# A change to a kernel

A Trainium2 kernel in raw Bass. Each change is traced through the code before it is run; then its result is given, and at the end why.

## The inputs

From the reference program:

~~~python
D_MODEL = 1024
BATCH = 1
SEQ = 512
DEPTH = 1
DEC_BATCH = 1
DEC_SEQ = 1024
PAST_LEN = 128
D_MIX = D_MODEL
A_WIDTH = D_MIX // 2
B_WIDTH = D_MIX - A_WIDTH
CHUNK = 128
A_HEADS = 4
A_HEAD_DIM = A_WIDTH // A_HEADS
POOL_WINDOWS = (2, 4, 8, 16)
B_GROUPS = len(POOL_WINDOWS)
B_GROUP_DIM = B_WIDTH // B_GROUPS
N_GROUPS = 4
EXPERTS_PER_GROUP = 8
N_EXPERTS = N_GROUPS * EXPERTS_PER_GROUP
TOP_K = 2
D_EXPERT = D_MODEL // 2
ROW_BLOCK = 128
N_MOD = 6
LN_EPS = 1e-5
ALPHA = (2.0 * DEPTH) ** 0.25
BETA = (8.0 * DEPTH) ** -0.25
kernel_name = "hybrid_sgu_pool_hmoe_encoder"
_drawn_inputs = setup_inputs
def setup_inputs(seed: int = 0) -> dict:
    key = jax.random.key(seed)
    ks = jax.random.split(key, 26)
    L = DEPTH
    def nrm(k, shape, s):
        return jax.random.normal(k, shape, jnp.float32) * s
    return {
        "x_prompt": nrm(ks[0], (BATCH, SEQ, D_MODEL), 1.0),
        "x_sample": nrm(ks[1], (DEC_BATCH, DEC_SEQ, D_MODEL), 1.0),
        "c_prompt": nrm(ks[2], (BATCH, D_MODEL), 1.0),
        "c_sample": nrm(ks[3], (DEC_BATCH, D_MODEL), 1.0),
        "w_ada": nrm(ks[4], (L, D_MODEL, N_MOD * D_MODEL), D_MODEL ** -0.5),
        "b_ada": nrm(ks[5], (L, N_MOD * D_MODEL), 0.02),
        "w_in": nrm(ks[6], (L, D_MODEL, 2 * A_WIDTH + B_WIDTH), D_MODEL ** -0.5),
        "v_norm_g": 1.0 + nrm(ks[7], (L, A_WIDTH), 0.02),
        "v_norm_b": nrm(ks[8], (L, A_WIDTH), 0.02),
        "w_spatial": nrm(ks[9], (L, A_HEADS, CHUNK, CHUNK), CHUNK ** -0.5),
        "b_spatial": 1.0 + nrm(ks[10], (L, A_HEADS, CHUNK), 0.1),
        "w_pool": nrm(ks[11], (L, B_GROUPS, B_GROUP_DIM, B_GROUP_DIM), B_GROUP_DIM ** -0.5),
        "pool_scale": 1.0 + nrm(ks[12], (L, B_WIDTH), 0.1),
        "w_out": nrm(ks[13], (L, D_MIX, D_MODEL), BETA * D_MIX ** -0.5),
        "ln1_g": 1.0 + nrm(ks[14], (L, D_MODEL), 0.02),
        "ln1_b": nrm(ks[15], (L, D_MODEL), 0.02),
        "w_route_group": nrm(ks[16], (L, D_MODEL, N_GROUPS), D_MODEL ** -0.5),
        "b_route_group": nrm(ks[17], (L, N_GROUPS), 0.01),
        "w_route_expert": nrm(ks[18], (L, D_MODEL, N_EXPERTS), D_MODEL ** -0.5),
        "b_route_expert": nrm(ks[19], (L, N_GROUPS, EXPERTS_PER_GROUP), 0.01),
        "w_gate_up": nrm(ks[20], (L, N_EXPERTS, D_MODEL, 2 * D_EXPERT), D_MODEL ** -0.5),
        "w_down": nrm(ks[21], (L, N_EXPERTS, D_EXPERT, D_MODEL), BETA * D_EXPERT ** -0.5),
        "ln2_g": 1.0 + nrm(ks[22], (L, D_MODEL), 0.02),
        "ln2_b": nrm(ks[23], (L, D_MODEL), 0.02),
    }
def setup_inputs(seed=0):
    import zlib
    import numpy as np
    out = dict(_drawn_inputs(seed))
    spreads = {}
    factors = {'v_norm_g': 5.944,
     'v_norm_b': 8.0,
     'b_route_group': 20.694,
     'b_route_expert': 13.566,
     'ln2_g': 7.961,
     'ln2_b': 8.214,
     'b_spatial': 3.036,
     'pool_scale': 2.76}
    for name, (base, spread) in spreads.items():
        noise = np.random.default_rng([zlib.crc32(name.encode()), seed]).standard_normal(out[name].shape)
        drawn = base * np.exp(spread * noise) if base else spread * noise
        out[name] = __import__('jax').numpy.asarray(drawn.astype(out[name].dtype))
    for name, factor in factors.items():
        out[name] = (out[name] * factor).astype(out[name].dtype)
    return out
~~~

## The kernel

This version passes the check below. Parts that the changes do not touch are left out, as marked.

~~~python
from contextlib import ExitStack
import concourse.bass as bass
from concourse import mybir
F32 = mybir.dt.float32
F32R = mybir.dt.float32r
I32 = mybir.dt.int32
ACT = mybir.ActivationFunctionType
ALU = mybir.AluOpType
AX = mybir.AxisListType
P = 128
D = 1024
KD = D // P
SEQS = (512, 1024)
T = sum(SEQS)
NT = T // P
SEQ_TILES = ((0, SEQS[0] // P), (SEQS[0] // P, NT))
AW = D // 2
HEADS = 4
WINDOWS = (2, 4, 8, 16)
NG = 4
EPG = 8
NE = NG * EPG
DE = D // 2
KE = DE // P
NMOD = 6
EPS = 1e-5
ALPHA = 2.0 ** 0.25
PAIRS = 2 * T
MAXBLK = (PAIRS + NE * P) // P
# ... lines 30 to 40 stand in the diff
    def done(self, ins):
        ins.then_inc(self.sem, 1)
        self.n += 1
    def sync(self):
        self.eng.wait_ge(self.sem, self.base + self.n)
# ... lines 46 to 48 left out
    def enter(self, i, per):
        self.start = self.base + self.n
        self.per = per
        self.base, self.n = self.start + i * per, 0
    def leave(self, count):
        assert self.n == self.per, (self.n, self.per)
        self.base, self.n = self.start + count * self.per, 0
def encoder(nc, ins, outs):
    ctx = ExitStack()
    with ctx:
        names = []
        def sem(name):
            names.append(name)
            return ctx.enter_context(nc.semaphore(name))
        base = (nc.sbuf_base + 63) // 64 * 64
        top = nc.sbuf_usable_end
        class Region:
            def __init__(self, start):
                self.at = start
            def take(self, name, shape, dt=F32):
                n = 4
                for s in shape[1:]:
                    n *= s
                t = nc.alloc_sbuf_tensor_at(name, list(shape), dt, offset=self.at)
                self.at += (n + 31) // 32 * 32
                assert self.at <= top, (name, self.at - top)
                return t
# ... lines 76 to 80 left out
        win_h = r.take("win_h", [P, KD, 3 * AW], F32R)
        win_l = r.take("win_l", [P, KD, 3 * AW], F32R)
        r = Region(W0)
# ... lines 84 to 86 left out
        r = Region(W0)
        gu_raw = r.take("gu_raw", [P, GU_SLOTS, 2, D])
        gu_h = r.take("gu_h", [P, GU_SLOTS, 2, D], F32R)
        dn_raw = r.take("dn_raw", [P, DN_SLOTS, 2, D])
        assert r.at <= C0
# ... lines 92 to 99 stand in the diff
        x1 = r.take("x1", [P, NT, D])
        r = Region(C0)
        router_w = r.take("router_w", [P, KD, NG + NE])
        router_b = r.take("router_b", [P, NG + NE])
        C1 = r.at
        TOP0 = top // 32 * 32 - 3744
        r = Region(TOP0)
        logits = r.take("logits", [P, NT, NG + NE])
# ... lines 108 to 111 left out
        KEPT0 = r.at
        ident = r.take("ident", [P, P])
        half_neg = r.take("half_neg", [P, 1])
        r = Region(C1)
# ... lines 116 to 118 left out
        w_spT = r.take("w_spT", [P, HEADS, P])
        b_sp = r.take("b_sp", [P, HEADS])
        w_pool = r.take("w_pool", [P, len(WINDOWS), P])
        pool_s = r.take("pool_s", [P, len(WINDOWS)])
# ... lines 123 to 133 stand in the diff
        p_sb = [r.take(f"p_sb{s}", [P, AW]) for s in range(2)]
        p_old = r.take("p_old", [P, AW])
        pooledT = r.take("pooledT", [P, len(WINDOWS), P])
        v_stat = r.take("v_stat", [P, 6])
# ... lines 138 to 149 stand in the diff
        xr = r.take("xr", [P, D])
        res = r.take("res", [P, D])
# ... lines 152 to 177 left out
        both = r.take("both", [P, NT, NE])
# ... lines 179 to 184 left out
        before = r.take("before", [P, NT + 1, NE])
# ... lines 186 to 226 left out
        ps = [ctx.enter_context(nc.psum_tensor(f"bank{b}", [P, 512], F32)) for b in range(8)]
        mod_d = nc.dram_tensor("mod_rows", (2, NMOD * D), F32).ap()
# ... lines 229 to 231 left out
        x_in = (ins["x_prompt"][0], ins["x_sample"][0])
        y_out = (outs[0][0], outs[1][0])
        def x_rows(q, t):
            return x_in[q][bass.ds((t - SEQ_TILES[q][0]) * P, P), :]
        def bcast(row, n):
            return row.to_broadcast([P, n])
        w_ada = ins["w_ada"][0].rearrange("(k p) n -> p k n", p=P)
        w_in = ins["w_in"][0].rearrange("(k p) n -> p k n", p=P)
        w_out = ins["w_out"][0].rearrange("(k p) n -> p k n", p=P)
# ... lines 241 to 247 stand in the diff
            " v_normed u_made u_gelu p_made p_kept p_copied s_made a_ready aT_made aT_copied pooled"
            " pooled_copied b_made b_copied"
# ... lines 250 to 256 left out
            " y_idx y_scattered"
            " last_loaded y_loaded_0 y_loaded_1 x1_loaded_0 x1_loaded_1 y_summed f_taken f_var f_rstd f_shift f_gained f_ready"
# ... lines 259 to 265 stand in the diff
        gu_loaded = [sem(f"gu_loaded{c}") for c in range(4)]
        dn_loaded = [sem(f"dn_loaded{c}") for c in range(2)]
        def gu_slot(buf, e, c):
            n = (4 * e + c) % GU_SLOTS
            return buf[:, n, :, :] if isinstance(n, int) else buf[:, bass.ds(n, 1), :, :].rearrange("p a k n -> p (a k) n")
# ... lines 271 to 322 stand in the diff
                elif k == 0:
                    sp.wait_ge(S["p_made"], NT)
# ... lines 325 to 327 left out
            def load_mod2(q):
                for dst, m in ((g1b, 2), (sc2b, 4), (sh2b, 3)):
                    sp.dma_start(dst[:], bcast(mod_d[q:q + 1, m * D:(m + 1) * D], D)).then_inc(S["mod2_loaded"], 16)
            sp.dma_start(ln_g[:], bcast(ins["ln1_g"], D)).then_inc(S["mod2_loaded"], 16)
            sp.dma_start(ln_b[:], bcast(ins["ln1_b"], D)).then_inc(S["mod2_loaded"], 16)
            load_mod2(0)
            def second(t, q, first=False):
                if not first:
                    sp.wait_ge(S["res_ready"], t)
                sp.dma_start(xr[:], x_rows(q, t)).then_inc(S["xr_loaded"], 16)
# ... lines 338 to 353 left out
            def load_gu(e, c):
# ... lines 355 to 358 left out
                src = w_gu[e, :, 2 * c:2 * c + 2, :] if isinstance(e, int) else w_gu[bass.ds(e, 1), :, 2 * c:2 * c + 2, :].rearrange("a p k n -> p (a k) n")
                sp.dma_start(gu_slot(gu_raw, e, c), src).then_inc(gu_loaded[c], 16)
            def load_dn(e, c):
# ... lines 362 to 365 left out
                src = w_dn[e, :, 2 * c:2 * c + 2, :] if isinstance(e, int) else w_dn[bass.ds(e, 1), :, 2 * c:2 * c + 2, :].rearrange("a p k n -> p (a k) n")
                sp.dma_start(dn_slot(dn_raw, e, c), src).then_inc(dn_loaded[c], 16)
# ... lines 368 to 399 left out
            for dst, src in ((g2b[0], mod_d[0:1, 5 * D:6 * D]), (g2b[1], mod_d[1:2, 5 * D:6 * D]),
                             (ln2_g, ins["ln2_g"]), (ln2_b, ins["ln2_b"])):
                sp.dma_start(dst[:], bcast(src, D)).then_inc(S["last_loaded"], 16)
# ... lines 403 to 419 left out
        def _(pool):
# ... lines 421 to 423 left out
            nc.gpsimd.affine_select(out=ident[:], in_=ident[:], compare_op=ALU.not_equal, fill=1.0, base=0,
                                    pattern=[[-1, P]], channel_multiplier=1).then_inc(S["ident_made"], 1)
# ... lines 426 to 429 left out
            for g, w in enumerate(WINDOWS):
                h = w // 2
                for b, shift in [(bands[:, v, g, :], 0) for v in range(3)] + [(band_prev[:, g, :], -P), (band_next[:, g, :], P)]:
                    st.done(nc.gpsimd.affine_select(out=b, in_=b, compare_op=ALU.is_ge, fill=0.0, base=shift + h,
                                                    pattern=[[-1, P]], channel_multiplier=1))
# ... lines 435 to 468 stand in the diff
                pool.wait_ge(S["x1_ready"], t + 1)
# ... lines 470 to 472 left out
                st.done(nc.gpsimd.tensor_tensor(h2[:], x1[:, t, :] if isinstance(t, int) else x1[:, bass.ds(t, 1), :].rearrange("p a n -> p (a n)"), sc2b[:], ALU.mult))
                st.sync()
                nc.gpsimd.tensor_tensor(h2[:], h2[:], sh2b[:], ALU.add).then_inc(S["h2_ready"], 1)
            def plus_one(n):
                pool.wait_ge(S["mod2_loaded"], 16 * n)
                st.done(nc.gpsimd.tensor_scalar(sc2b[:], sc2b[:], 1.0, None, ALU.add))
# ... lines 479 to 544 left out
            def f_add(i, s):
# ... lines 546 to 548 left out
                nc.gpsimd.tensor_tensor(fin[s][:], r2[s][:], ln2_b[:], ALU.add).then_inc(S["f_ready"], 1)
# ... lines 550 to 555 left out
            with pool.Fori(1, NT // 2 - 1) as i:
# ... lines 557 to 559 left out
            for s in range(2):
                pool.wait_ge(S["f_gained"], NT - 1 + s)
                pool.wait_ge(S[f"f_stored_{s}"], 16 * (NT // 2 - 1))
                nc.gpsimd.tensor_tensor(fin[s][:], r2[s][:], ln2_b[:], ALU.add).then_inc(S["f_ready"], 1)
        @block.scalar
        def _(act):
            act.wait_ge(S["c_loaded"], 32)
# ... lines 567 to 584 stand in the diff
                    act.wait_ge(S["s_made"], t)
                nc.scalar.activation(v_sb[:], ps[2][:], ACT.Gelu_apprx_tanh).then_inc(S["v_gelu"], 1)
                if nxt:
                    high_x(t + 1, 1 - s)
                act.wait_ge(S["u_made"], t + 1)
                if not (isinstance(t, int) and t == 0):
                    act.wait_ge(S["a_ready"], t)
                nc.scalar.activation(u_sb[:], ps[3][:], ACT.Gelu_apprx_tanh).then_inc(S["u_gelu"], 1)
                if prev:
                    copy_aT(t - 1)
                act.wait_ge(S["p_made"], t + 1)
                if not (isinstance(t, int) and t < 2):
                    act.wait_ge(S["p_kept"], t - 1)
                nc.scalar.activation(p_sb[s][:], ps[4][:], ACT.Copy).then_inc(S["p_copied"], 1)
            def copy_aT(t):
                act.wait_ge(S["aT_made"], t + 1)
                dst = z2T[:, t, 0:4, :] if isinstance(t, int) else z2T[:, bass.ds(t, 1), 0:4, :].rearrange("p a k m -> p (a k) m")
                nc.scalar.activation(dst, ps[6][:].rearrange("p (k m) -> p k m", k=4), ACT.Copy).then_inc(S["aT_copied"], 1)
            high_x(0, 0)
            z_tile(0, 0, True, False)
            z_tile(1, 1, True, True)
            with act.Fori(1, NT // 2 - 1) as i:
                for s in range(2):
                    z_tile(2 * i + s, s, True, True)
            z_tile(NT - 2, 0, True, True)
            z_tile(NT - 1, 1, False, True)
            copy_aT(NT - 1)
# ... lines 612 to 617 stand in the diff
                    act.wait_ge(S["mix_made"], t - 1)
                src = z2T[:, t, :, :] if isinstance(t, int) else z2T[:, bass.ds(t, 1), :, :].rearrange("p a k m -> p (a k) m")
                nc.scalar.activation(z2_h[s][:], src, ACT.Copy).then_inc(S["z2_h_made"], 1)
            def normalise(t):
                act.wait_ge(S["shift_ready"], t + 1)
                nc.scalar.activation(res[:], res[:], ACT.Identity, scale=rstd[:, 0:1], bias=nmr[:, 0:1]).then_inc(S["res_normed"], 1)
# ... lines 624 to 650 left out
            def high_gu(e, c):
                act.wait_ge(gu_loaded[c], 16 * (e + 1))
                nc.scalar.activation(gu_slot(gu_h, e, c), gu_slot(gu_raw, e, c), ACT.Copy).then_inc(S["gu_split_h"], 1)
            def high_dn(e, c):
                act.wait_ge(dn_loaded[c], 16 * (e + 1))
                nc.scalar.activation(dn_slot(dn_h, e, c), dn_slot(dn_raw, e, c), ACT.Copy).then_inc(S["dn_split_h"], 1)
# ... lines 657 to 661 left out
            def high_aT(i):
                act.wait_ge(S["aT_e_made"], i + 1)
                nc.scalar.activation(aT_h[:], ps[4][:].rearrange("p (k m) -> p k m", k=KE), ACT.Copy).then_inc(S["aT_h_made"], 1)
# ... lines 665 to 708 left out
            def f_norm(t, s):
                act.wait_ge(S["f_shift"], t + 1)
                nc.scalar.activation(r2[s][:], r2[s][:], ACT.Identity, scale=rstd2[s][:, 0:1], bias=nmr2[s][:, 0:1]).then_inc(S["f_scaled"], 1)
            def store_y(t, s, q):
                act.wait_ge(S["f_ready"], t + 1)
                nc.scalar.dma_start(y_out[q][bass.ds((t - SEQ_TILES[q][0]) * P, P), :], fin[s][:]).then_inc(S[f"f_stored_{s}"], 16)
            f_norm(0, 0)
            f_norm(1, 1)
            for q, (lo, hi) in enumerate(SEQ_TILES):
                last = hi if hi < NT else NT - 2
                with act.Fori(lo // 2, last // 2) as i:
# ... lines 720 to 726 left out
        @block.vector
# ... lines 728 to 733 stand in the diff
                st.done(nv.tensor_scalar(bands[:, 0, g, :], band_prev[:, 0, :], float(h), float(w), ALU.add, ALU.min))
                st.done(nv.tensor_scalar(bands[:, 2, g, :], band_prev[:, 0, :], -1.0, float(P + h), ALU.mult, ALU.add))
# ... lines 736 to 743 left out
            for g, w in enumerate(WINDOWS):
# ... lines 745 to 747 left out
            dve.wait_ge(S["ident_made"], 1)
# ... lines 749 to 770 stand in the diff
                nv.tensor_tensor(dst, ps[6][:].rearrange("p (k m) -> p k m", k=4),
                                 pool_s[:, :, None].to_broadcast([P, 4, P]), ALU.mult).then_inc(S["b_copied"], 1)
            def pooled_copy(t):
                dve.wait_ge(S["pooled"], t + 1)
# ... lines 775 to 781 stand in the diff
                dve.wait_ge(S["v_gelu"], t + 1)
                st.done(nv.bn_stats(v_stat[:], v_sb[:]))
                st.sync_apart()
# ... lines 785 to 790 stand in the diff
                st.done(nv.tensor_tensor(v_sb[:], v_sb[:], vg[:], ALU.mult))
                st.sync()
                nv.tensor_tensor(v_sb[:], v_sb[:], vb[:], ALU.add).then_inc(S["v_normed"], 1)
                if nxt:
# ... lines 795 to 800 stand in the diff
                    dve.wait_ge(S["aT_made"], t)
                for h in range(HEADS):
                    c = slice(h * P, (h + 1) * P)
                    last = nv.scalar_tensor_tensor(a_sb[:, c], ps[5][:, c], b_sp[:, h:h + 1], u_sb[:, c], ALU.add, ALU.mult)
                last.then_inc(S["a_ready"], 1)
# ... lines 806 to 818 stand in the diff
            pooled_copy(NT - 1)
            b_out(NT - 1)
            for k in range(KD):
                dve.wait_ge(S["wout_h_made"], k + 1)
                nv.tensor_tensor(wout_l[:, k, :], wout_raw[k % 4][:], wout_h[:, k, :].bitcast(F32), ALU.subtract).then_inc(S["wout_l_made"], 1)
            def low_z(t, s):
                dve.wait_ge(S["z2_h_made"], t + 1)
                src = z2T[:, t, :, :] if isinstance(t, int) else z2T[:, bass.ds(t, 1), :, :].rearrange("p a k m -> p (a k) m")
                nv.tensor_tensor(z2_l[s][:], src, z2_h[s][:].bitcast(F32), ALU.subtract).then_inc(S["z2_l_made"], 1)
            def second(t, s):
# ... lines 829 to 836 left out
                nv.scalar_tensor_tensor(res[:], xr[:], ALPHA, res[:], ALU.mult, ALU.add).then_inc(S["res_ready"], 1)
# ... lines 838 to 843 left out
                nv.tensor_scalar(mv[:, 1:2], mv[:, 1:2], EPS, None, ALU.add).then_inc(S["var_ready"], 1)
                dve.wait_ge(S["rstd_ready"], t + 1)
                nv.scalar_tensor_tensor(nmr[:], mv[:, 0:1], -1.0, rstd[:], ALU.mult, ALU.mult).then_inc(S["shift_ready"], 1)
            def x1_out(t):
# ... lines 848 to 850 left out
                dst = x1[:, t, :] if isinstance(t, int) else x1[:, bass.ds(t, 1), :].rearrange("p a n -> p (a n)")
                nv.tensor_tensor(dst, res[:], ln_b[:], ALU.add).then_inc(S["x1_ready"], 1)
            def logits_out(t):
                dve.wait_ge(S["logit_made"], t + 1)
                dst = logits[:, t, :] if isinstance(t, int) else logits[:, bass.ds(t, 1), :].rearrange("p a n -> p (a n)")
                nv.tensor_tensor(dst, ps[6][:, 0:NG + NE], router_b[:], ALU.add).then_inc(S["logit_read"], 1)
# ... lines 857 to 871 left out
            with dve.Fori(2, NT // 2 - 1) as i:
                st.enter(i - 2, 2 * 6)
                for s in range(2):
                    norm_tile(2 * i + s, s)
            st.leave(NT // 2 - 3)
            norm_tile(NT - 2, 0, nxt=False)
            norm_tile(NT - 1, 1, nxt=False)
            logits_out(NT - 2)
# ... lines 880 to 888 stand in the diff
                step(nv.tensor_reduce(em[:], tmp, AX.X, ALU.max))
                step(nv.tensor_tensor(dst, tmp, em[:, :, None].to_broadcast([P, NT, n]), ALU.is_equal))
            step(nv.tensor_reduce(gmax[:], G, AX.X, ALU.max))
            nv.tensor_tensor(g_a[:], G, gmax[:, :, None].to_broadcast([P, NT, NG]), ALU.subtract).then_inc(S["g_shifted"], 1)
            first_max(g_b[:], g_b[:], gmax, G, NG)
            step(nv.tensor_scalar(g_b[:], g_b[:], -1.0, FAR, ALU.add, ALU.mult))
            step(nv.tensor_tensor(e2[:].rearrange("p t (g e) -> p t g e", g=NG), E.rearrange("p t (g e) -> p t g e", g=NG),
                                  g_b[:, :, :, None].to_broadcast([P, NT, NG, EPG]), ALU.add))
            step(nv.tensor_reduce(v1[:], e2[:], AX.X, ALU.max))
            first_max(oh[0][:], e_t[:], v1, e2[:], NE)
            step(nv.scalar_tensor_tensor(e2[:], oh[0][:], -2 * FAR, e2[:], ALU.mult, ALU.add))
            step(nv.tensor_reduce(v2[:], e2[:], AX.X, ALU.max))
            first_max(oh[1][:], e_t[:], v2, e2[:], NE)
            nv.tensor_tensor(both[:], oh[0][:], oh[1][:], ALU.add).then_inc(S["sel_ready"], 1)
            nv.tensor_tensor(v2[:], v2[:], v1[:], ALU.subtract).then_inc(S["top_diff"], 1)
# ... lines 904 to 969 left out
            def low_gu(e, c):
                dve.wait_ge(S["gu_split_h"], 4 * e + c + 1)
                nv.tensor_tensor(gu_slot(gu_l, e, c), gu_slot(gu_raw, e, c), gu_slot(gu_h, e, c).bitcast(F32), ALU.subtract).then_inc(S["gu_split_l"], 1)
            def low_dn(e, c):
                dve.wait_ge(S["dn_split_h"], 2 * e + c + 1)
                nv.tensor_tensor(dn_slot(dn_l, e, c), dn_slot(dn_raw, e, c), dn_slot(dn_h, e, c).bitcast(F32), ALU.subtract).then_inc(S["dn_split_l"], 1)
            def gate(i):
# ... lines 977 to 979 left out
                nv.tensor_tensor(act_a[:], ps[1][:], act_s[:], ALU.mult).then_inc(S["act_ready"], 1)
            def low_aT(i):
                dve.wait_ge(S["aT_h_made"], i + 1)
                nv.tensor_tensor(aT_l[:], ps[4][:].rearrange("p (k m) -> p k m", k=KE), aT_h[:].bitcast(F32), ALU.subtract).then_inc(S["aT_l_made"], 1)
# ... lines 984 to 1015 left out
            def f_sum(i, s, q):
# ... lines 1017 to 1025 left out
                nv.scalar_tensor_tensor(r2[s][:], x1t[s][:], ALPHA, r2[s][:], ALU.mult, ALU.add).then_inc(S["f_taken"], 1)
# ... lines 1027 to 1032 left out
                nv.tensor_scalar(mv2[s][:, 1:2], mv2[s][:, 1:2], EPS, None, ALU.add).then_inc(S["f_var"], 1)
            def f_gain(t, s):
                dve.wait_ge(S["f_scaled"], t + 1)
                nv.tensor_tensor(r2[s][:], r2[s][:], ln2_g[:], ALU.mult).then_inc(S["f_gained"], 1)
            def f_offset(t, s):
                dve.wait_ge(S["f_rstd"], t + 1)
                nv.scalar_tensor_tensor(nmr2[s][:], mv2[s][:, 0:1], -1.0, rstd2[s][:], ALU.mult, ALU.mult).then_inc(S["f_shift"], 1)
# ... lines 1040 to 1044 left out
            for q, (lo, hi) in enumerate(((1, SEQ_TILES[0][1] // 2), (SEQ_TILES[1][0] // 2, NT // 2))):
# ... lines 1046 to 1051 left out
                st.leave(hi - lo)
            f_gain(NT - 1, 1)
        @block.tensor
        def _(pe):
            mm = nc.tensor.matmul
            def three(out, lh, ll, rh, rl, start, stop):
                mm(out, lh, rh, start=start, stop=False)
                mm(out, lh, rl, start=False, stop=False)
                return mm(out, ll, rh, start=False, stop=stop)
# ... lines 1061 to 1087 stand in the diff
            def z_part(out, s, part):
                c = slice(part * AW, (part + 1) * AW)
                for k in range(KD):
                    last = three(out, hT_h[s][:, k, :], hT_l[s][:, k, :], win_h[:, k, c], win_l[:, k, c], k == 0, k == KD - 1)
                return last
            def w_pool_mm(t):
# ... lines 1094 to 1096 left out
                for g in range(4):
                    last = mm(ps[6][:, g * P:(g + 1) * P], w_pool[:, g, :], pooledT[:, g, :], start=True, stop=True)
# ... lines 1099 to 1106 left out
            def pool_mm(t, s, kind, prev, nxt, prev_src=p_old):
# ... lines 1108 to 1115 left out
                for g in range(4):
                    c = slice(g * P, (g + 1) * P)
                    last = mm(ps[7][:, c], p_sb[s][:, c], bands[:, kind, g, :], start=True, stop=not (prev or nxt))
                    if prev:
                        last = mm(ps[7][:, c], prev_src[:, c], band_prev[:, g, :], start=False, stop=not nxt)
                    if nxt:
                        last = mm(ps[7][:, c], p_sb[1 - s][:, c], band_next[:, g, :], start=False, stop=True)
                last.then_inc(S["pooled"], 1)
            def z_tile(t, s, nxt, b2, prev, edge=(1, True, True)):
                pe.wait_ge(S["hT_l_made"], t + 1)
                if not (isinstance(t, int) and t == 0):
                    pe.wait_ge(S["v_gelu"], t)
                z_part(ps[2][:], s, 1).then_inc(S["v_made"], 1)
                if nxt:
# ... lines 1130 to 1140 stand in the diff
                pe.wait_ge(S["v_normed"], t + 1)
                if not (isinstance(t, int) and t == 0):
                    pe.wait_ge(S["a_ready"], t)
# ... lines 1144 to 1154 stand in the diff
            z_tile(0, 0, True, False, False)
            z_tile(1, 1, True, False, True, first_t)
            z_tile(2, 0, True, True, True)
            z_tile(3, 1, True, True, True)
            z_tile(4, 0, True, True, True, last_t)
            z_tile(5, 1, True, True, True, first_t)
            with pe.Fori(3, NT // 2 - 1) as i:
                for s in range(2):
                    z_tile(2 * i + s, s, True, True, True)
            z_tile(NT - 2, 0, True, True, True)
# ... lines 1165 to 1217 left out
            mm(ps[1][:, 0:NT * NE], ones[:], sel, start=True, stop=True).then_inc(S["ranks_made"], 1)
# ... lines 1219 to 1235 left out
            def gate_up(i, e):
# ... lines 1237 to 1239 left out
                for c in range(4):
                    pe.wait_ge(S["gu_split_l"], 4 * e + c + 1)
                    w_h, w_l = gu_slot(gu_h, e, c), gu_slot(gu_l, e, c)
                    for b in range(2):
                        n = slice(512 * b, 512 * (b + 1))
                        for k in range(2):
                            kk = 2 * c + k
# ... lines 1247 to 1255 left out
            def down(i, e):
                pe.wait_ge(S["aT_l_made"], i + 1)
                pe.wait_ge(S["y_ready"], i + 1)
                for c in range(2):
                    pe.wait_ge(S["dn_split_l"], 2 * e + c + 1)
                    w_h, w_l = dn_slot(dn_h, e, c), dn_slot(dn_l, e, c)
                    for b in range(2):
                        n = slice(512 * b, 512 * (b + 1))
                        for k in range(2):
                            kk = 2 * c + k
# ... lines 1266 to 1304 left out
def kernel(**inputs):
# ... lines 1306 to 1309 left out
    arrays, ins = {}, {}
    for name in INPUTS:
        a = np.ascontiguousarray(inputs[name])
        arrays[f"in_{name}"] = a
        ins[name] = nc.dram_tensor(f"in_{name}", a.shape, mybir.dt.from_np(a.dtype), kind="ExternalInput").ap()
# ... lines 1315 to 1318 left out
~~~

## The check

Each version is built for the chip and then run in the instruction-level simulator with its race detector on. The run must end, and the outputs must be finite and agree with the reference within bounds. A version can fail by a data race, a semaphore race, a deadlock, NaN or inf, wrong values, a read of memory that it has not written, or a refusal by the build. The simulator fills memory that was never written with NaN and refuses most reads of bytes that still belong to an earlier tile.

## Change 1, to the kernel above

~~~diff
--- before.py
+++ after.py
@@ -30,11 +30,16 @@
 TAB = MAXBLK + 2
 NO_ROW = 4096.0
 FAR = 1e30
-ADA_N = 512
-CH = 4
 GU_SLOTS = 7
 DN_SLOTS = 4
+ADA_N = 256
 N_ADA = NMOD * D // ADA_N
+N_ADA1 = 2 * D // ADA_N
+ADA_PER_TILE = 3
+ADA_TILES = -(-(N_ADA - N_ADA1) // ADA_PER_TILE)
+CB = NMOD * KD
+ADA_SLOTS = 6
+WIN_SLOTS = 4
 class Steps:
     def __init__(self, eng, sem, carrier):
         self.eng, self.sem, self.carrier, self.base, self.n = eng, sem, carrier, 0, 0
@@ -92,8 +97,7 @@
         gu_l = Region(W0).take("gu_l", [P, GU_SLOTS, 2, D], F32R)
         dn_l = Region(W0 + 2 * GU_SLOTS * 2 * D * 4).take("dn_l", [P, DN_SLOTS, 2, D], F32R)
         r = Region(Z0)
-        ada = [r.take(f"ada{s}", [P, CH, ADA_N]) for s in range(3)]
-        b_ada_sb = r.take("b_ada_sb", [2, NMOD * D])
+        ada = [r.take(f"ada{s}", [P, KD, ADA_N]) for s in range(ADA_SLOTS)]
         r = Region(Z0)
         z2T = r.take("z2T", [P, NT, KD, P])
         r = Region(Z0)
@@ -123,11 +127,21 @@
         vg = r.take("vg", [P, AW])
         vb = r.take("vb", [P, AW])
         B0 = r.at
-        sc1 = r.take("sc1", [P, D])
-        sh1 = r.take("sh1", [P, D])
+        c_in = r.take("c_in", [2 * KD, P])
+        c_act = r.take("c_act", [2 * KD, P])
+        cT = r.take("cT", [P, 2 * KD])
+        bias_rows = r.take("bias_rows", [CB, P])
+        bias = r.take("bias", [P, CB])
+        mod = r.take("mod", [P, 2, CB])
+        gain1 = r.take("gain1", [P, 2, KD])
+        mod_rows = r.take("mod_rows", [2 * CB, P])
         xs = r.take("xs", [P, D])
-        hT_h = [r.take(f"hT_h{s}", [P, KD, P], F32R) for s in range(2)]
-        hT_l = [r.take(f"hT_l{s}", [P, KD, P], F32R) for s in range(2)]
+        hT = r.take("hT", [P, KD, P])
+        hT_h = [r.take("hT_h0", [P, KD, P], F32R)]
+        hT_l = [r.take("hT_l0", [P, KD, P], F32R)]
+        B1 = r.at
+        hT_h.append(r.take("hT_h1", [P, KD, P], F32R))
+        hT_l.append(r.take("hT_l1", [P, KD, P], F32R))
         u_sb = r.take("u_sb", [P, AW])
         v_sb = r.take("v_sb", [P, AW])
         a_sb = r.take("a_sb", [P, AW])
@@ -138,12 +152,9 @@
         v_mv = r.take("v_mv", [P, 2])
         v_rstd = r.take("v_rstd", [P, 1])
         assert r.at <= KEPT0
-        r = Region(B0)
-        mod = r.take("mod", [2, NMOD * D])
-        win_raw = [r.take(f"win_raw{s}", [P, 3 * AW]) for s in range(2)]
-        c_in = r.take("c_in", [2 * KD, P])
-        c_act = r.take("c_act", [2 * KD, P])
-        cT = r.take("cT", [P, 2 * KD])
+        r = Region(B1)
+        win_raw = [r.take(f"win_raw{s}", [P, 3 * AW]) for s in range(WIN_SLOTS)]
+        assert r.at <= KEPT0
         r = Region(C1)
         z2_h = [r.take(f"z2_h{s}", [P, KD, P], F32R) for s in range(2)]
         z2_l = [r.take(f"z2_l{s}", [P, KD, P], F32R) for s in range(2)]
@@ -241,7 +252,7 @@
         w_gu = ins["w_gate_up"][0].rearrange("e (k p) n -> e p k n", p=P)
         w_dn = ins["w_down"][0].rearrange("e (k p) n -> e p k n", p=P)
         S = {n: sem(n) for n in (
-            "c_loaded small_loaded ada_bias c_silu cT_made cT_copied ident_made ident_zero"
+            "c_loaded small_loaded ada_bias c_silu cT_made biasT_made cT_copied mod_made modT_made ident_made ident_zero"
             " consts_made mod_row mod_stored wsp_loaded wspT_made wspT_copied band_edge"
             " band_made bands_ready win_h_made win_l_made"
             " mod1_loaded x_loaded h_ready xT_made hT_h_made hT_l_made v_made v_gelu v_stats v_rs"
@@ -259,7 +270,7 @@
             " f_stored_0 f_stored_1"
             " f_scaled dve_steps pool_steps dve_carrier pool_carrier sp_carrier"
         ).split()}
-        ada_loaded = [sem(f"ada_loaded{s}") for s in range(3)]
+        ada_loaded = [sem(f"ada_loaded{s}") for s in range(ADA_SLOTS)]
         ada_used = sem("ada_used")
         win_loaded = [sem(f"win_loaded{k}") for k in range(KD)]
         wout_loaded = [sem(f"wout_loaded{k}") for k in range(KD)]
@@ -271,52 +282,65 @@
         def dn_slot(buf, e, c):
             n = (2 * e + c) % DN_SLOTS
             return buf[:, n, :, :] if isinstance(n, int) else buf[:, bass.ds(n, 1), :, :].rearrange("p a k n -> p (a k) n")
+        def ada_slot(n):
+            if n < N_ADA1:
+                return n % ADA_SLOTS, n // ADA_SLOTS + 1
+            half = ADA_SLOTS // 2
+            m = n - N_ADA1
+            had = len([i for i in range(N_ADA1) if i % ADA_SLOTS == half + m % half])
+            return half + m % half, had + m // half + 1
+        def last_in_slot(n):
+            before = [i for i in range(n) if ada_slot(i)[0] == ada_slot(n)[0]]
+            return before[-1] if before else None
+        def ada_of(t):
+            lo = N_ADA1 + ADA_PER_TILE * t
+            return range(min(lo, N_ADA), min(lo + ADA_PER_TILE, N_ADA))
         block = ctx.enter_context(nc.Block())
         @block.sync
         def _(sp):
             sp.dma_start(c_in[0:KD, :], ins["c_prompt"].rearrange("a (k p) -> (a k) p", p=P)).then_inc(S["c_loaded"], 16)
             sp.dma_start(c_in[KD:2 * KD, :], ins["c_sample"].rearrange("a (k p) -> (a k) p", p=P)).then_inc(S["c_loaded"], 16)
-            sp.dma_start(b_ada_sb[:], ins["b_ada"].to_broadcast([2, NMOD * D])).then_inc(S["ada_bias"], 16)
-            n = 0
-            for j in range(N_ADA):
-                for kk in range(KD // CH):
-                    if n >= 3:
-                        sp.wait_ge(ada_used, n - 2)
-                    sp.dma_start(ada[n % 3][:], w_ada[:, kk * CH:(kk + 1) * CH, j * ADA_N:(j + 1) * ADA_N]).then_inc(ada_loaded[n % 3], 16)
-                    n += 1
-                if j == 0:
-                    for dst, src in ((vg[:], bcast(ins["v_norm_g"], AW)), (vb[:], bcast(ins["v_norm_b"], AW)),
-                                     (w_pool[:], ins["w_pool"][0].rearrange("g c d -> c g d")),
-                                     (router_w[:, :, 0:NG], ins["w_route_group"][0].rearrange("(k p) n -> p k n", p=P)),
-                                     (router_w[:, :, NG:NG + NE], ins["w_route_expert"][0].rearrange("(k p) n -> p k n", p=P)),
-                                     (router_b[:, 0:NG], bcast(ins["b_route_group"], NG)),
-                                     (router_b[:, NG:NG + NE], bcast(ins["b_route_expert"].rearrange("a g e -> a (g e)"), NE))):
-                        sp.dma_start(dst, src).then_inc(S["small_loaded"], 16)
-                    with nc.allow_non_contiguous_dma(reason="1024 words in all"):
-                        sp.dma_start(b_sp[:], ins["b_spatial"][0].rearrange("h q -> q h")).then_inc(S["small_loaded"], 16)
-                        sp.dma_start(pool_s[:], ins["pool_scale"][0].rearrange("(g c) -> c g", c=P)).then_inc(S["small_loaded"], 16)
-                    sp.dma_start(w_spT[:], ins["w_spatial"][0].rearrange("h q p -> q h p")).then_inc(S["wsp_loaded"], 16)
+            sp.dma_start(bias_rows[:], ins["b_ada"].rearrange("a (c p) -> (a c) p", p=P)).then_inc(S["ada_bias"], 16)
+            def load_ada(n):
+                slot, before = ada_slot(n)[0], last_in_slot(n)
+                if before is not None:
+                    sp.wait_ge(ada_used, before + 1)
+                sp.dma_start(ada[slot][:], w_ada[:, :, n * ADA_N:(n + 1) * ADA_N]).then_inc(ada_loaded[slot], 16)
+            def load_x(t, q):
+                if not (isinstance(t, int) and t == 0):
+                    sp.wait_ge(S["xT_made"], t)
+                sp.dma_start(xs[:], x_rows(q, t)).then_inc(S["x_loaded"], 16)
+            load_ada(0)
+            sp.dma_start(w_spT[:], ins["w_spatial"][0].rearrange("h q p -> q h p")).then_inc(S["wsp_loaded"], 16)
+            for n in range(1, N_ADA1):
+                load_ada(n)
+            load_x(0, 0)
             for k in range(KD):
-                if k >= 2:
-                    sp.wait_ge(S["win_l_made"], k - 1)
-                sp.dma_start(win_raw[k % 2][:], w_in[:, k, :]).then_inc(win_loaded[k], 16)
-            sp.wait_ge(S["mod_row"], N_ADA)
-            sp.dma_start(mod_d, mod[:]).then_inc(S["mod_stored"], 16)
+                if k >= WIN_SLOTS:
+                    sp.wait_ge(S["win_l_made"], k - WIN_SLOTS + 1)
+                sp.dma_start(win_raw[k % WIN_SLOTS][:], w_in[:, k, :]).then_inc(win_loaded[k], 16)
+            for dst, src in ((vg[:], bcast(ins["v_norm_g"], AW)), (vb[:], bcast(ins["v_norm_b"], AW)),
+                             (w_pool[:], ins["w_pool"][0].rearrange("g c d -> c g d")),
+                             (router_w[:, :, 0:NG], ins["w_route_group"][0].rearrange("(k p) n -> p k n", p=P)),
+                             (router_w[:, :, NG:NG + NE], ins["w_route_expert"][0].rearrange("(k p) n -> p k n", p=P)),
+                             (router_b[:, 0:NG], bcast(ins["b_route_group"], NG)),
+                             (router_b[:, NG:NG + NE], bcast(ins["b_route_expert"].rearrange("a g e -> a (g e)"), NE))):
+                sp.dma_start(dst, src).then_inc(S["small_loaded"], 16)
+            with nc.allow_non_contiguous_dma(reason="1024 words in all"):
+                sp.dma_start(b_sp[:], ins["b_spatial"][0].rearrange("h q -> q h")).then_inc(S["small_loaded"], 16)
+                sp.dma_start(pool_s[:], ins["pool_scale"][0].rearrange("(g c) -> c g", c=P)).then_inc(S["small_loaded"], 16)
+            for n in ada_of(0):
+                load_ada(n)
+            load_x(1, 0)
+            for t in range(ADA_TILES):
+                load_x(t + 2, 0 if t + 2 < SEQ_TILES[0][1] else 1)
+                for n in ada_of(t + 1):
+                    load_ada(n)
+            sp.wait_ge(S["mod_row"], 1)
+            sp.dma_start(mod_d.rearrange("s (c j) -> (s c) j", j=P), mod_rows[:]).then_inc(S["mod_stored"], 16)
+            with sp.Fori(ADA_TILES + 2, NT) as t:
+                load_x(t, 1)
             sp.wait_ge(S["mod_stored"], 16)
-            def load_mod1(q):
-                sp.dma_start(sc1[:], bcast(mod_d[q:q + 1, D:2 * D], D)).then_inc(S["mod1_loaded"], 16)
-                sp.dma_start(sh1[:], bcast(mod_d[q:q + 1, 0:D], D)).then_inc(S["mod1_loaded"], 16)
-            def load_x(t, q):
-                sp.wait_ge(S["xT_made"], t)
-                sp.dma_start(xs[:], x_rows(q, t)).then_inc(S["x_loaded"], 16)
-            load_mod1(0)
-            sp.dma_start(xs[:], x_rows(0, 0)).then_inc(S["x_loaded"], 16)
-            for t in range(1, 4):
-                load_x(t, 0)
-            sp.wait_ge(S["h_ready"], 4)
-            load_mod1(1)
-            with sp.Fori(4, NT) as t:
-                load_x(t, 1)
             for k in range(KD):
                 if k >= 4:
                     sp.wait_ge(S["wout_l_made"], k - 3)
@@ -435,34 +459,9 @@
                     st.sync()
                     nc.gpsimd.affine_select(out=b, in_=b, compare_op=ALU.is_gt, fill=0.0, base=h - shift,
                                             pattern=[[1, P]], channel_multiplier=-1).then_inc(S["band_made"], 1)
-            def modulate(t):
-                if isinstance(t, int) and t == 0:
-                    pool.wait_ge(S["mod1_loaded"], 32)
-                    st.done(nc.gpsimd.tensor_scalar(sc1[:], sc1[:], 1.0, None, ALU.add))
-                    st.sync()
-                if isinstance(t, int) and t == 4:
-                    pool.wait_ge(S["mod1_loaded"], 64)
-                    st.done(nc.gpsimd.tensor_scalar(sc1[:], sc1[:], 1.0, None, ALU.add))
-                    st.sync()
-                pool.wait_ge(S["x_loaded"], 16 * (t + 1))
-                st.done(nc.gpsimd.tensor_tensor(xs[:], xs[:], sc1[:], ALU.mult))
-                st.sync()
-                nc.gpsimd.tensor_tensor(xs[:], xs[:], sh1[:], ALU.add).then_inc(S["h_ready"], 1)
-            def v_power(t):
+            with pool.Fori(0, NT) as t:
                 pool.wait_ge(S["v_stats"], t + 1)
                 nc.gpsimd.tensor_tensor(v_rstd[:], v_mv[:, 1:2], half_neg[:], ALU.pow).then_inc(S["v_rs"], 1)
-            modulate(0)
-            modulate(1)
-            for t in (0, 1, 2):
-                v_power(t)
-                modulate(t + 2)
-            with pool.Fori(3, NT - 2) as t:
-                st.enter(t - 3, 1)
-                v_power(t)
-                modulate(t + 2)
-            st.leave(NT - 5)
-            v_power(NT - 2)
-            v_power(NT - 1)
             def second(t):
                 pool.wait_ge(S["var_ready"], t + 1)
                 nc.gpsimd.tensor_tensor(rstd[:], mv[:, 1:2], half_neg[:], ALU.pow).then_inc(S["rstd_ready"], 1)
@@ -567,18 +566,18 @@
             nc.scalar.activation(c_act[:], c_in[:], ACT.Silu).then_inc(S["c_silu"], 1)
             act.wait_ge(S["cT_made"], 1)
             nc.scalar.activation(cT[:], ps[0][:, 0:2 * KD], ACT.Copy).then_inc(S["cT_copied"], 1)
+            act.wait_ge(S["biasT_made"], 1)
+            nc.scalar.activation(bias[:], ps[0][:, P:P + CB], ACT.Copy).then_inc(S["cT_copied"], 1)
             act.wait_ge(S["wspT_made"], 1)
             nc.scalar.activation(w_spT[:], ps[1][:].rearrange("p (h q) -> p h q", h=HEADS), ACT.Copy).then_inc(S["wspT_copied"], 1)
             for k in range(KD):
                 act.wait_ge(win_loaded[k], 16)
-                nc.scalar.activation(win_h[:, k, :], win_raw[k % 2][:], ACT.Copy).then_inc(S["win_h_made"], 1)
+                nc.scalar.activation(win_h[:, k, :], win_raw[k % WIN_SLOTS][:], ACT.Copy).then_inc(S["win_h_made"], 1)
             def high_x(t, s):
-                act.wait_ge(S["xT_made"], t + 1)
+                act.wait_ge(S["h_ready"], t + 1)
                 if not (isinstance(t, int) and t < 2):
                     act.wait_ge(S["p_made"], t - 1)
-                for b in range(2):
-                    last = nc.scalar.activation(hT_h[s][:, 4 * b:4 * b + 4, :], ps[b][:].rearrange("p (k m) -> p k m", k=4), ACT.Copy)
-                last.then_inc(S["hT_h_made"], 1)
+                nc.scalar.activation(hT_h[s][:], hT[:], ACT.Copy).then_inc(S["hT_h_made"], 1)
             def z_tile(t, s, nxt, prev):
                 act.wait_ge(S["v_made"], t + 1)
                 if not (isinstance(t, int) and t == 0):
@@ -612,6 +611,7 @@
             for k in range(KD):
                 act.wait_ge(wout_loaded[k], 16)
                 nc.scalar.activation(wout_h[:, k, :], wout_raw[k % 4][:], ACT.Copy).then_inc(S["wout_h_made"], 1)
+            act.wait_ge(S["mod_stored"], 16)
             act.wait_ge(S["b_copied"], NT)
             def high_z(t, s):
                 if not (isinstance(t, int) and t < 2):
@@ -728,6 +728,9 @@
         def _(dve):
             st = Steps(dve, S["dve_steps"], S["dve_carrier"])
             nv = nc.vector
+            def step(ins):
+                st.done(ins)
+                st.sync()
             dve.wait_ge(S["consts_made"], 1)
             for g, w in enumerate(WINDOWS):
                 h = w // 2
@@ -749,22 +752,29 @@
             last = nv.tensor_tensor(bands[:].rearrange("p v g m -> p (v g) m"), bands[:].rearrange("p v g m -> p (v g) m"),
                                     ident[:, None, :].to_broadcast([P, 12, P]), ALU.subtract)
             last.then_inc(S["bands_ready"], 1)
-            dve.wait_ge(S["ada_bias"], 16)
-            for j in range(N_ADA):
-                dve.wait_ge(ada_used, (j + 1) * KD // CH)
-                c = slice(j * ADA_N, (j + 1) * ADA_N)
-                nv.tensor_tensor(mod[:, c], ps[2 + j % 2][0:2, :], b_ada_sb[:, c], ALU.add).then_inc(S["mod_row"], 1)
+            def mod_out(bank, columns, n):
+                lo = 2 * n - columns
+                dve.wait_ge(ada_used, n)
+                nv.tensor_tensor(mod[:, :, lo:2 * n], ps[bank][:, 0:2 * columns].rearrange("p (c s) -> p s c", s=2),
+                                 bias[:, None, lo:2 * n].to_broadcast([P, 2, columns]), ALU.add).then_inc(S["mod_made"], 1)
+            dve.wait_ge(S["cT_copied"], 2)
+            mod_out(2, 2 * N_ADA1, N_ADA1)
+            dve.wait_ge(S["mod_made"], 1)
+            step(nv.tensor_scalar(gain1[:], mod[:, :, KD:2 * KD], 1.0, None, ALU.add))
+            def low_x(t, s):
+                dve.wait_ge(S["hT_h_made"], t + 1)
+                nv.tensor_tensor(hT_l[s][:], hT[:], hT_h[s][:].bitcast(F32), ALU.subtract).then_inc(S["hT_l_made"], 1)
+            def modulate(t, q):
+                dve.wait_ge(S["xT_made"], t + 1)
+                for k in range(KD):
+                    last = nv.tensor_scalar(hT[:, k, :], ps[k // 4][:, (k % 4) * P:(k % 4 + 1) * P],
+                                            gain1[:, q, k:k + 1], mod[:, q, k:k + 1], ALU.mult, ALU.add)
+                last.then_inc(S["h_ready"], 1)
+            modulate(0, 0)
             for k in range(KD):
                 dve.wait_ge(S["win_h_made"], k + 1)
-                nv.tensor_tensor(win_l[:, k, :], win_raw[k % 2][:], win_h[:, k, :].bitcast(F32), ALU.subtract).then_inc(S["win_l_made"], 1)
+                nv.tensor_tensor(win_l[:, k, :], win_raw[k % WIN_SLOTS][:], win_h[:, k, :].bitcast(F32), ALU.subtract).then_inc(S["win_l_made"], 1)
             dve.wait_ge(S["small_loaded"], 16 * 9)
-            dve.wait_ge(S["mod_stored"], 16)
-            def low_x(t, s):
-                dve.wait_ge(S["hT_h_made"], t + 1)
-                for b in range(2):
-                    last = nv.tensor_tensor(hT_l[s][:, 4 * b:4 * b + 4, :], ps[b][:].rearrange("p (k m) -> p k m", k=4),
-                                            hT_h[s][:, 4 * b:4 * b + 4, :].bitcast(F32), ALU.subtract)
-                last.then_inc(S["hT_l_made"], 1)
             def b_out(t):
                 dve.wait_ge(S["b_made"], t + 1)
                 dst = z2T[:, t, 4:8, :] if isinstance(t, int) else z2T[:, bass.ds(t, 1), 4:8, :].rearrange("p a k m -> p (a k) m")
@@ -775,7 +785,7 @@
                 if not (isinstance(t, int) and t == 0):
                     dve.wait_ge(S["b_made"], t)
                 nv.tensor_copy(pooledT[:], ps[7][:].rearrange("p (g m) -> p g m", g=4)).then_inc(S["pooled_copied"], 1)
-            def z_tile(t, s, nxt, b2, pl):
+            def z_tile(t, s, nxt, b2, pl, q=1):
                 if not (isinstance(t, int) and t < 2):
                     dve.wait_ge(S["pooled"], t - 1)
                     nv.tensor_copy(p_old[:], p_sb[s][:]).then_inc(S["p_kept"], 1)
@@ -785,6 +795,8 @@
                 st.done(nv.bn_aggr(v_mv[:], v_stat[:]))
                 st.sync()
                 nv.tensor_scalar(v_mv[:, 1:2], v_mv[:, 1:2], EPS, None, ALU.add).then_inc(S["v_stats"], 1)
+                if nxt:
+                    modulate(t + 1, q)
                 dve.wait_ge(S["v_rs"], t + 1)
                 st.done(nv.tensor_scalar(v_sb[:], v_sb[:], v_mv[:, 0:1], v_rstd[:, 0:1], ALU.subtract, ALU.mult))
                 st.sync()
@@ -795,6 +807,12 @@
                     low_x(t + 1, 1 - s)
                 if b2:
                     b_out(t - 2)
+                if isinstance(t, int) and t < ADA_TILES:
+                    chunks = ada_of(t)
+                    mod_out(7, 2 * len(chunks), chunks[-1] + 1)
+                    if t == ADA_TILES - 1:
+                        dve.wait_ge(S["modT_made"], 1)
+                        nv.tensor_copy(mod_rows[:], ps[7][0:2 * CB, 0:P]).then_inc(S["mod_row"], 1)
                 dve.wait_ge(S["s_made"], t + 1)
                 dve.wait_ge(S["u_gelu"], t + 1)
                 if not (isinstance(t, int) and t == 0):
@@ -806,13 +824,13 @@
                 if pl:
                     pooled_copy(t - 1)
             low_x(0, 0)
-            z_tile(0, 0, True, False, False)
-            z_tile(1, 1, True, False, True)
-            with dve.Fori(1, NT // 2 - 1) as i:
-                st.enter(i - 1, 8)
+            for t in range(ADA_TILES):
+                z_tile(t, t % 2, True, t >= 2, t >= 1, 0 if t + 1 < SEQ_TILES[0][1] else 1)
+            with dve.Fori(ADA_TILES // 2, NT // 2 - 1) as i:
+                st.enter(i - ADA_TILES // 2, 8)
                 for s in range(2):
                     z_tile(2 * i + s, s, True, True, True)
-            st.leave(NT // 2 - 2)
+            st.leave(NT // 2 - 1 - ADA_TILES // 2)
             z_tile(NT - 2, 0, True, True, True)
             z_tile(NT - 1, 1, False, True, True)
             b_out(NT - 2)
@@ -880,9 +898,6 @@
             logits_out(NT - 1)
             dve.wait_ge(S["rt_consts"], 6)
             G, E = logits[:, :, 0:NG], logits[:, :, NG:NG + NE]
-            def step(ins):
-                st.done(ins)
-                st.sync()
             def first_max(dst, tmp, mx, src, n):
                 step(nv.tensor_tensor(tmp, src, mx[:, :, None].to_broadcast([P, NT, n]), ALU.is_ge))
                 step(nv.tensor_tensor(tmp, tmp, rev[:, None, 0:n].to_broadcast([P, NT, n]), ALU.mult))
@@ -1061,27 +1076,27 @@
             pe.wait_ge(S["ident_made"], 1)
             pe.wait_ge(S["c_silu"], 1)
             nc.tensor.transpose(ps[0][:, 0:2 * KD], c_act[:], ident[0:2 * KD, 0:2 * KD]).then_inc(S["cT_made"], 1)
+            pe.wait_ge(S["ada_bias"], 16)
+            nc.tensor.transpose(ps[0][:, P:P + CB], bias_rows[:], ident[0:CB, 0:CB]).then_inc(S["biasT_made"], 1)
             pe.wait_ge(S["wsp_loaded"], 16)
             for h in range(HEADS):
                 last = nc.tensor.transpose(ps[1][:, h * P:(h + 1) * P], w_spT[:, h, :], ident[:])
             last.then_inc(S["wspT_made"], 1)
             pe.wait_ge(S["cT_copied"], 1)
             c_cols = cT[:].rearrange("p (s k) -> p k s", s=2)
-            n = 0
-            for j in range(N_ADA):
-                if j >= 2:
-                    pe.wait_ge(S["mod_row"], j - 1)
-                out = ps[2 + j % 2][0:2, :]
-                for kk in range(KD // CH):
-                    pe.wait_ge(ada_loaded[n % 3], 16 * (n // 3 + 1))
-                    for k in range(kk * CH, (kk + 1) * CH):
-                        last = mm(out, c_cols[:, k, :], ada[n % 3][:, k % CH, :], start=k == 0, stop=k == KD - 1)
-                    last.then_inc(ada_used, 1)
-                    n += 1
+            def ada_mm(out, n):
+                slot, count = ada_slot(n)
+                pe.wait_ge(ada_loaded[slot], 16 * count)
+                for c in range(ADA_N // P):
+                    for k in range(KD):
+                        last = mm(out[:, 2 * c:2 * c + 2], ada[slot][:, k, c * P:(c + 1) * P], c_cols[:, k, :], start=k == 0, stop=k == KD - 1)
+                last.then_inc(ada_used, 1)
+            for n in range(N_ADA1):
+                ada_mm(ps[2][:, 4 * n:4 * n + 4], n)
             def transposes(t):
-                pe.wait_ge(S["h_ready"], t + 1)
-                if not (isinstance(t, int) and t == 0):
-                    pe.wait_ge(S["hT_l_made"], t)
+                pe.wait_ge(S["x_loaded"], 16 * (t + 1))
+                if not (isinstance(t, int) and t == 0):
+                    pe.wait_ge(S["h_ready"], t)
                 for k in range(KD):
                     last = nc.tensor.transpose(ps[k // 4][:, (k % 4) * P:(k % 4 + 1) * P], xs[:, k * P:(k + 1) * P], ident[:])
                 last.then_inc(S["xT_made"], 1)
@@ -1130,11 +1145,19 @@
                     transposes(t + 1)
                 if b2:
                     w_pool_mm(t - 2)
+                taken = isinstance(t, int) and t < ADA_TILES
+                if taken:
+                    pe.wait_ge(S["mod_made"], t + 1)
+                    for j, n in enumerate(ada_of(t)):
+                        ada_mm(ps[7][:, 4 * j:4 * j + 4], n)
                 if not (isinstance(t, int) and t == 0):
                     pe.wait_ge(S["u_gelu"], t)
                 z_part(ps[3][:], s, 0).then_inc(S["u_made"], 1)
                 if prev:
                     a_transposes(t - 1)
+                if taken and t == ADA_TILES - 1:
+                    pe.wait_ge(S["mod_made"], t + 2)
+                    nc.tensor.transpose(ps[7][0:2 * CB, 0:P], mod[:].rearrange("p s c -> p (s c)"), ident[:]).then_inc(S["modT_made"], 1)
                 if not (isinstance(t, int) and t == 0):
                     pe.wait_ge(S["p_copied"], t)
                 z_part(ps[4][:], s, 2).then_inc(S["p_made"], 1)
@@ -1144,11 +1167,16 @@
                 for h in range(HEADS):
                     last = mm(ps[5][:, h * P:(h + 1) * P], w_spT[:, h, :], v_sb[:, h * P:(h + 1) * P], start=True, stop=True)
                 last.then_inc(S["s_made"], 1)
+                if taken:
+                    pe.wait_ge(S["mod_made"], t + 2)
+                    if t == ADA_TILES - 1:
+                        pe.wait_ge(S["mod_row"], 1)
                 if prev:
                     pool_mm(t - 1, 1 - s, *edge)
             pe.wait_ge(S["wspT_copied"], 1)
+            pe.wait_ge(S["cT_copied"], 2)
+            transposes(0)
             pe.wait_ge(S["bands_ready"], 1)
-            transposes(0)
             pe.wait_ge(S["win_l_made"], KD)
             pe.wait_ge(S["small_loaded"], 16 * 9)
             first_t, last_t = (0, False, True), (2, True, False)
~~~

### Trace

1. The hunks in order.
- Constants: `ADA_N = 256`, `N_ADA = 24`, `N_ADA1 = 8`, `ADA_TILES = ceil(16/3) = 6`, `CB = 48`, six `ada` slots, four `win_raw` slots.
- `ada` becomes 6 × [128, 8, 256] at `Z0`, aliasing `z2T`.
- New `c_in`, `cT`, `bias_rows`, `bias`, `mod`, `gain1`, `mod_rows`, `hT` after `B0`; `win_raw` moves to `B1`.
- New semaphores `biasT_made`, `mod_made`, `modT_made`; helpers `ada_slot`, `last_in_slot`, `ada_of`.
- SP: loads reordered; `mod_rows` stored to `mod_d`.
- GpSimd: `modulate` removed, with its waits on `mod1_loaded` and `x_loaded`.
- ScalarE: new copy of `ps[0][:, 128:176]` into `bias`; `high_x` reads `hT`; a wait on `mod_stored`.
- VectorE: `mod_out` (banks 2, 7), `modulate` (banks 0, 1), `low_x` from `hT`; the wait on `mod_stored` removed.
- TensorE: bias transpose into `ps[0]`, `ada_mm` into banks 2 and 7, `mod` transpose into bank 7; waits of `transposes` changed.

2. Bank 0 at the start. TensorE issues:
`transpose(ps[0][:, 0:2 * KD], c_act[:], ...).then_inc(S["cT_made"], 1)`, then `pe.wait_ge(S["ada_bias"], 16)`, then `transpose(ps[0][:, P:P + CB], bias_rows[:], ...)`.
ScalarE does `act.wait_ge(S["cT_made"], 1)` and then reads `ps[0][:, 0:2 * KD]`.
Both outputs span 128 partitions of bank 0: columns 0:16 for the read, 128:176 for the write.
Question: is the second transpose ordered against that ScalarE read? The read waits only for the first transpose. The second transpose waits only on a DMA semaphore. TensorE's `pe.wait_ge(S["cT_copied"], 1)` stands after the bias transpose and after the four `w_spT` transposes. The bias DMA is third on SP and does not depend on ScalarE, so no chain links them. The Trainium skill, "PSUM — Partial Sum Buffer", states that a TensorE write and a ScalarE read on one bank × quadrant collide even at disjoint columns, and that guarding must go by bank. The two accesses are unordered on every schedule, in the first instructions of the kernel. In the passing version the next write of bank 0 came after the wait on `cT_copied`. This is a new bank conflict.

3. Later use of bank 0. `transposes(0)` overwrites banks 0 and 1. It follows `pe.wait_ge(S["wspT_copied"], 1)` and `pe.wait_ge(S["cT_copied"], 2)`, so both ScalarE reads are complete. TensorE's wait for `cT_copied >= 1` is met by the first of two ScalarE instructions, whose queue is FIFO. Closed by those waits.

4. Slots of `ada`. Chunks 0..5 take slots 0..5 at count 1; chunks 6, 7 take slots 0, 1 at count 2. Chunk 8: m = 0, slot 3, `had` = 1 (chunk 3), count 2. Chunk 11: slot 3, count 3. Chunk 23: m = 15, slot 3, count 1 + 5 + 1 = 7, matching loads 3, 8, 11, 14, 17, 20, 23. Refill waits `ada_used >= before + 1`: chunk 6 waits 1, chunk 8 waits 4, chunk 11 waits 9. Each `ada_mm` increments once, so the counts agree.

5. Does `ada` collide with `z2T`? Each slot and each `z2T` tile is 8192 bytes per partition, so slot s is tile s. Late chunks use slots 3..5 only; tiles 0..2 are written after chunk 7 is consumed. Tile 3 is first written by `copy_aT(3)` in ScalarE's `z_tile(4)`, after `aT_made >= 4`, which TensorE raises in its `z_tile(4)`. But `ada_of(5)` = chunk 23 uses slot 3. SP loads it at loop trip t = 4 after `ada_used >= 21`, which is chunk 20 of `ada_of(4)` = 20..22, consumed in TensorE's `z_tile(4)` before `a_transposes(3)`. So the DMA of chunk 23 writes slot 3 while `copy_aT(3)` writes bytes 0..2047 of the same tile, with no wait between them. TensorE reads slot 3 again in `z_tile(5)`, and `b_out(3)` writes its second half in VectorE's `z_tile(5)` before `mod_out` waits on `ada_used`. Both names are taken first from `Region(Z0)`, so the alias is exact. This is a second unordered pair, a DMA write against a ScalarE write, and it also destroys the finished tile 3 or chunk 23. Tile 4 against slot 4: the last chunk there is 21, used in TensorE's `z_tile(4)`; `copy_aT(4)` follows `aT_made >= 5`, which is later. That one holds.

6. `ada_mm` groups. Output `ps[2][:, 4n+2c : 4n+2c+2]`, eight matmuls per group, each group finished before the next `start`. A later `start` clears bits and keeps data. `mod_out(2, 16, 8)`: `lo = 0`, columns 0:32 read as (c s), into `mod[:, :, 0:16]`; column 2n+c holds rows 128(2n+c) onward, matching `bias`. For t = 0: chunks 8..10, `mod_out(7, 6, 11)`, `lo = 16`, up to 22. For t = 5: `mod_out(7, 2, 24)`, 46:48. All 48 columns are written before the transpose at `mod_made >= 7`.

7. Bank 2 reuse. `z_part(ps[2])` of tile 0 follows `hT_l_made >= 1`, raised by VectorE after `mod_out` and its wait `mod_made >= 1`. Ordered.

8. Bank 7. `ada_mm` in `z_tile(t)` overwrites the `pool_mm(t - 2)` result, which `pooled_copy(t - 2)` reads at the end of VectorE's `z_tile(t - 1)`. The printed wait `mod_made >= t + 1` comes from `mod_out` earlier in that same VectorE tile, so it does not cover the copy. The waits at the head of `w_pool_mm(t - 2)` are left out; its need for `pooledT` is where that order would lie. In the other direction `pool_mm` follows `mod_made >= t + 2`, and `mod_row >= 1` at t = 5.

9. `hT` and `xs`. `modulate(t + 1)` overwrites `hT`. ScalarE's `high_x(t)` is covered by `low_x(t)` waiting on `hT_h_made`. VectorE's own read in `low_x(t)` precedes step waits of the next tile. `transposes(t)` waits `h_ready >= t`; `load_x(t)` waits `xT_made >= t`. The sequence index is 0 for tiles 1..3 and 1 from tile 4, on SP and VectorE alike.

10. `win_raw` at `B1` aliases `hT_h1`, `hT_l1`, `u_sb`, `v_sb` and later buffers. Their first writes follow `v_made >= 1`, after `pe.wait_ge(S["win_l_made"], KD)`. Its size, 24576 bytes, ends inside the span of those buffers, which exceed 18432 bytes before `pooledT` is counted: 8192 + 3 × 2048 + 3 × 2048 + 2048 = 22528, plus 96 of statistics. So `win_raw` ends 1952 bytes past them. The total against `KEPT0` cannot be formed, since `C0` is left out.

11. Liveness. TensorE's `z_tile(t)` needs chunks `ada_of(t)`. SP issues `load_x(t + 2)` after `xT_made >= t + 2`, raised in TensorE's `z_tile(t)` by `transposes(t + 1)`, then loads `ada_of(t + 1)`. `ada_of(0)` precedes `load_x(1)`. No cycle appears. The VectorE loop runs i = 3, 4 for tiles 6..9, and `st.leave(2)` matches.

12. Weighing. First met is the bank 0 conflict of step 2, unordered on every schedule. Next is the overlap of chunk 23 with `z2T` tile 3 in step 5, a same-byte race that does not depend on bank-level detection. Both are data races. A space refusal is possible but not shown by the printed lines. The forecast is failure by a data race.

Verdict before the run: it fails with a data race (chance of passing: 5 in 100).

### Result

The version failed with a data race.

~~~text
PsumBankConflict: PSUM bank conflict (core 0): Activation READ(bank0) and the earlier PE WRITE(bank0) both use PSUM bank 0, partitions 0-31, and nothing orders them: the earlier instruction is PE instruction #2 and engine Activation is only synchronized with PE instructions through #1.
Prior Instruction I-3429 :  PE Matmult wait:S[ada_bias]>=16 out=[dt.float32@bank0_set+128:[[512, 128], [1, 48]]] in=[dt.float32@ident_77_set:[[128, 48], [1, 48]], dt.float32@bias_rows_91_set:[[128, 48], [1, 128]]] start_tensor_calc=True stop_tensor_calc=True is_transpose=True tile_size=(64, 128) tile_position=(0, 0)  update:S[biasT_made]++1
Current Instruction I-1167 : ACT Activation wait:S[cT_made]>=1 out=[dt.float32@cT_90_set:[[16, 128], [1, 16]]] in=[dt.float32@bank0_set:[[512, 128], [1, 16]], 0, 1, 0] func=ActivationFunctionType.Copy  update:S[cT_copied]++1
~~~

## Trying a fix

Step 2 found it. The PE transpose waiting `S[ada_bias]>=16` writes bank 0 from column 128, 48 wide; the Activation waiting `S[cT_made]>=1` reads 16 columns there. PE instruction #2 needs a wait for `cT_copied` before it.

~~~diff
--- before.py
+++ after.py
@@ -1078,4 +1078,5 @@
             nc.tensor.transpose(ps[0][:, 0:2 * KD], c_act[:], ident[0:2 * KD, 0:2 * KD]).then_inc(S["cT_made"], 1)
             pe.wait_ge(S["ada_bias"], 16)
+            pe.wait_ge(S["cT_copied"], 1)
             nc.tensor.transpose(ps[0][:, P:P + CB], bias_rows[:], ident[0:CB, 0:CB]).then_inc(S["biasT_made"], 1)
             pe.wait_ge(S["wsp_loaded"], 16)
~~~

The added wait orders the bias transpose after the first ScalarE copy, which needs only `cT_made`, so no cycle arises; the second copy already waits for `biasT_made`. Step 5's overlap does not hold: a `z2T` tile takes 8 × 128 × 4 = 4096 bytes, so slot 3 covers tiles 6 and 7, written after chunk 23 is used. Bank 7 likely rests on the left-out wait in `w_pool_mm`. That remains the main risk; passing is likely. Chance of passing: 87 in 100.

The patched version passed the check.

The run confirms the cause and the forecast. The patch cures the fault: the bias transpose now follows the first ScalarE copy, and the change is otherwise kept. TensorE issues in order, so the `w_spT` transposes now also stand behind that copy, and the patch makes the later `pe.wait_ge(S["cT_copied"], 1)` redundant. A bank idle at that point, and next written by TensorE only after `pe.wait_ge(S["cT_copied"], 2)`, would also do for the bias. The forecast's remark on bank 7 was a guess at left-out lines; the patched version was not run on a chip.

## Why change 1 failed

The rule comes from the Trainium skill, "PSUM — Partial Sum Buffer": two engines on one bank × quadrant collide whatever the columns. The `cT` copy also stands in the earlier kernel, where the next write of bank 0, `transposes(0)`, followed the wait on `cT_copied`. A chip would be harmed whenever the two overlap in time: status 1004 and likely a wrong `cT` (not run).

The trace in hindsight. Step 2 decided it and named the reported pair.

Step 1 calls `c_in`, `cT` and `mod` new; the earlier kernel already took all three from `Region(B0)`, `mod` with another shape.

Step 5 is false where it gives each `z2T` tile 8192 bytes: a tile is 4096 bytes, so slot s covers tiles 2s and 2s + 1. `copy_aT(6)`, the first write into slot 3, waits `aT_made >= 7`, after chunk 23 is consumed in `z_tile(5)`. That second race, repeated in step 12, does not exist; the patched version keeps the layout and passed.

Step 10's "ends inside the span" is false; it ends 1952 bytes past, as the step then computes.

Steps 8 and 10 rested on left-out lines. The build accepted the space; bank 7 passed in the simulator only.

To carry over. When a change adds a TensorE write into free columns of a PSUM bank that ScalarE or VectorE reads or writes, check that semaphores order it against each such access in the same 32-partition quadrant, whatever the columns. When testing an SBUF alias, compute the bytes per slot from each shape separately.
